# A change to a kernel

A Trainium2 kernel in raw Bass. Each change is traced through the code before it is run; then its result is given, and at the end why.

## The inputs

From the reference program:

~~~python
D_MODEL = 1024
BATCH = 1
SEQ = 256
DEPTH = 2
HEAD_DIM = 64
N_HEADS = D_MODEL // HEAD_DIM
D_FF = 4 * D_MODEL
DECAY_LORA = 64
AAA_LORA = 64
GATE_LORA = 160
N_SHIFT_MIX = 6
BLOCK_Q = 128
N_A_LAYERS = DEPTH // 2
N_B_LAYERS = DEPTH - N_A_LAYERS
NORM_EPS = 1e-6
GN_EPS = 64e-5
N_MIXERS = 2
NEG = -1e30
D_FF_2 = 4 * D_MODEL
RET_HEADS = 4
RET_DK = D_MODEL // RET_HEADS
RET_DV = 2 * RET_DK
RET_CHUNK = 128
RET_THETA = 10000.0
RET_IN = 2 * RET_HEADS * RET_DK + 2 * RET_HEADS * RET_DV
MOBA_HEADS = 8
MOBA_DH = D_MODEL // MOBA_HEADS
MOBA_BLOCK = 256
MOBA_TOPK = 3
MOBA_QCHUNK = 8
ROPE_THETA = 500000.0
ROPE_DIM = MOBA_DH // 4
MOBA_IN = 3 * MOBA_HEADS * MOBA_DH
_drawn_inputs = setup_inputs
def setup_inputs(seed=0):
    out = dict(first_inputs(seed))
    for name, value in second_inputs(seed + 1).items():
        if name != "x":
            out[name + "_2"] = value
    return out
def setup_inputs(seed=0):
    import zlib
    import numpy as np
    out = dict(_drawn_inputs(seed))
    spreads = {}
    factors = {'rwkv_w1': 8.0,
     'rwkv_w2': 8.0,
     'rwkv_a0': 2.977,
     'rwkv_a1': 3.052,
     'rwkv_a2': 3.171,
     'rwkv_k_k': 4.025,
     'rwkv_lnx_w': 2.787,
     'rwkv_lnx_b': 5.155,
     'kv_norm_g': 2.99,
     'k_norm_g': 5.84,
     'attn_norm_g': 5.918,
     'q_norm_g': 6.089,
     'ln_mlp_post_1_2': 2.787,
     'ln_mix_post_1_2': 2.904}
    for name, (base, spread) in spreads.items():
        noise = np.random.default_rng([zlib.crc32(name.encode()), seed]).standard_normal(out[name].shape)
        drawn = base * np.exp(spread * noise) if base else spread * noise
        out[name] = __import__('jax').numpy.asarray(drawn.astype(out[name].dtype))
    for name, factor in factors.items():
        out[name] = (out[name] * factor).astype(out[name].dtype)
    return out
~~~

## The kernel

This version passes the check below. Parts that the changes do not touch are left out, as marked.

~~~python
from contextlib import ExitStack
import numpy as np
import concourse.bass as bass
from concourse import mybir
F32 = mybir.dt.float32
F32R = mybir.dt.float32r
ACT = mybir.ActivationFunctionType
ALU = mybir.AluOpType
AXX = mybir.AxisListType.X
P = 128
D = 1024
T = 256
FF = 4096
MT = T // P
KT = D // P
RAW_RING, SPLIT_RING = 4, 2
UK, UN = 4, 512
# ... lines 18 to 25 left out
GEMMS = [("k", 8, 2), ("v", 8, 2), ("r", 8, 2), ("rwo", 8, 2), ("mlp0", 0, 0),
# ... lines 27 to 32 left out
MLP_STEPS = FF // UN
MLP_UNITS = 4 * MLP_STEPS
def plan():
    u0, chunk0, u, g = {}, {}, 0, 0
    readers = []
    for name, kt, nn in GEMMS:
        u0[name], chunk0[name] = u, g
        if kt == 0:
            u += MLP_UNITS
            continue
        readers += [READER[name]] * nn
        u += nn * kt // UK
# ... lines 45 to 50 left out
U0, CHUNK0, READ_COUNT, UNITS = plan()
# ... lines 52 to 55 left out
TURNS = [("rwkv", "rwkv_norm_g", 8, True, 0), ("rwo", None, 8, False, 0), ("mlp0", "mlp_norm_g0", 8, True, 0),
# ... lines 57 to 60 left out
TI = {t[0]: i for i, t in enumerate(TURNS)}
def turn_counts():
    turned, split, normed, b, s, n = [], [], [], 0, 0, 0
    for name, _, kt, norm, _ in TURNS:
# ... lines 65 to 67 left out
        b += kt // 2
        s += kt // 2 if name != "rwkv" else 0
        n += 1 if norm else 0
    return turned, split, normed
TURNED0, SPLIT0, NORM0 = turn_counts()
RESIDUALS = {"rwkv": 0, "mlp0": 4, "kv": 8, "mlp1": 12, "ret": 16, "mlp2": 20, "moba": 24, "mlp3": 28}
RESIDUALS_AFTER_POST = [20, 24, 28, 32]
def constants():
    f = np.float32
    i = np.arange(P)
    c = {"ident": np.eye(P, dtype=f)}
# ... lines 79 to 113 left out
CONST_KEEP = ["ident", "pair_masks", "first_mask", "level_masks", "head_window", "head_blocks", "head_halves", "causal"]
def build(nc, a, out):
    with ExitStack() as ctx:
        def sb(name, shape, dt=F32):
            return ctx.enter_context(nc.sbuf_tensor(name, shape, dt))
        def sem(name):
            return ctx.enter_context(nc.semaphore(name))
        X = sb("X", [P, MT, D])
# ... lines 122 to 129 stand in the diff
        small = sb("small", [P, 128])
        att_nmax = sb("att_nmax", [P, 4, MT])
        att_sum = sb("att_sum", [P, NH, MT])
        ret_sums = sb("ret_sums", [P, RET_H * MT])
        NA = 24320
        arena = sb("arena", [P, NA])
        psum = [ctx.enter_context(nc.psum_tensor(f"bank{i}", [P, 512], F32)) for i in range(8)]
        def at(off, *dims):
            n = int(np.prod(dims))
            assert off + n <= NA, (off, dims)
            v = arena[:, off:off + n]
            names = "abcd"[:len(dims)]
            if len(dims) == 1:
                return v
            return v.rearrange(f"p ({' '.join(names)}) -> p {' '.join(names)}", **dict(zip(names, dims)))
# ... lines 145 to 147 left out
        def bank_kt(b):
            return psum[b][:, :].rearrange("p (a t) -> p a t", a=2)
        norm_ss = small[:, 18:22].rearrange("p (m n) -> p m n", m=2)
        norm_ms, norm_rstd = small[:, 2:4], small[:, 4:6]
        norm_sd = small[:, 6:8]
        post_ss = small[:, 8:12].rearrange("p (m n) -> p m n", m=2)
        post_ms, post_sd, post_rstd = small[:, 12:14], small[:, 14:16], small[:, 16:18]
        eps_col = small[:, 22:23]
        bonus = small[:, 32:64]
# ... lines 157 to 163 stand in the diff
        w2s, a2s, g2a, g2b = at(10496, D), at(11520, D), at(12544, D), at(13568, D)
        rT, kT, V, G = at(14592, KT, T), at(16640, KT, T), at(18688, MT, D), at(20736, MT, D)
        tw, ta, sga, sgb = at(22784, T), at(23040, T), at(23296, T), at(23552, T)
        k16 = kT.rearrange("p k (c t) -> p (k c) t", c=2)
        sT, aT, lwT = at(0, KT, T), at(2080, KT, T), at(4128, KT, T)
        LW = P + 1
# ... lines 170 to 174 left out
        Y = at(0, MT, D)
# ... lines 176 to 179 left out
        PADS = [[at(1024, 2, 4, P), at(15408, 2, 4, P)],
                [raw[:, 2].rearrange("p (a s) (h t) -> p a s h t", a=2, h=4)[:, 1], at(15408, 2, 4, P)]]
# ... lines 182 to 184 left out
        BONUS = raw[:, 2].rearrange("p k (a t) -> p (k a) t", a=2)
        YQ = raw[:, 2, 0]
        LNROW = raw[:, 3].rearrange("p (i k) n -> p i (k n)", i=2)
        ones, mids = at(24064, P), small[:, 104:120].unsqueeze(2)
        SPREAD = at(23040, KT, P)
        fK, fKP, fV, fQ = at(0, KT, T), at(8240, NH, T), at(12336, MT, D), at(14384, KT, T)
# ... lines 191 to 195 left out
        fO, fCAUSAL = at(22192, MT, D), at(7200, 384)
        rDEC, rCOS, rSIN = at(0, RET_H, T), at(1024, T), at(1280, T)
        rQ, rK = at(1536, RET_H, 2, T), at(7168, RET_H, 2, T)
        rV, rG = at(9216, MT, 2 * D), at(13312, MT, 2 * D)
# ... lines 200 to 203 left out
        PTMP = at(22272, 2, MT, UN)
        mQ, mCOS, mSIN, mSWAP, mCAUSAL = at(0, KT, T), at(2048, T), at(2304, T), at(2560, ROPE), at(2592, 384)
        mTMP, mTMP2 = at(2976, 2, T), at(3488, 2, T)
        mK, mV = at(7168, KT, T), at(9216, MT, D)
        mL, mE, mPT = at(11264, 2, 384), at(12032, 2, 384), at(12800, 2, 384)
        mO = at(13568, MT, D)
        raw_landed = [sem(f"raw_landed{i}") for i in range(RAW_RING)]
        hi_done, lo_done, unit_used = sem("hi_done"), sem("lo_done"), sem("unit_used")
        acc_read = {"act": sem("acc_read_act"), "dve": sem("acc_read_dve")}
        spread_in = sem("spread_in")
        x_in = [sem(f"x_in{i}") for i in range(4)]
        ident_in, const_in, vecs_in, lora_in = sem("ident_in"), sem("const_in"), sem("vecs_in"), sem("lora_in")
        lnrow_in, fox_in, ret_in, moba_in = sem("lnrow_in"), sem("fox_in"), sem("ret_in"), sem("moba_in")
        post_in, out_done = sem("post_in"), sem("out_done")
        ss_done, ms_done, sd_done, rstd_done, xn_ready = (sem(n) for n in (
            "ss_done", "ms_done", "sd_done", "rstd_done", "xn_ready"))
        xn_act = sem("xn_act")
        turned, turned_hi, turned_lo, hT_ready = sem("turned"), sem("turned_hi"), sem("turned_lo"), sem("hT_ready")
# ... lines 222 to 229 stand in the diff
        lw_ready, centred, exps_ready, sq_ready, sums_ready, sums_ms, sums_sd, rn_ready, rn_spread, spread_read = (
            sem(n) for n in ("lw_ready", "centred", "exps_ready", "sq_ready", "sums_ready", "sums_ms", "sums_sd",
                             "rn_ready", "rn_spread", "spread_read"))
        bonus_prod, bonus_sum, bonus_read, prepared, rho_ready, scale_ready = (sem(n) for n in (
            "bonus_prod", "bonus_sum", "bonus_read", "prepared", "rho_ready", "scale_ready"))
        padded, pair_prod, pair_masked, first_ready, first_turned, inv_ready, half_prod, half_masked, step_prod, \
            rhs_prod, rhs_ready, sa_prod, sa_ready, y_prod, y_ready, keys_turned, keys_ready, state_prod, \
            state_ready = (sem(n) for n in (
# ... lines 238 to 240 left out
        kappa_ready, cleared = sem("kappa_ready"), sem("cleared")
        doubled, inv_prod, inv_doubled = sem("doubled"), sem("inv_prod"), sem("inv_doubled")
        y_centred, y_squared, gn_ms, gn_sd, y_done, gate_ready = (sem(n) for n in (
            "y_centred", "y_squared", "gn_ms", "gn_sd", "y_done", "gate_ready"))
        f_prod, f_z, f_abs, f_ln, negc_ready, zeroed, bias_in = (sem(n) for n in (
            "f_prod", "f_z", "f_abs", "f_ln", "negc_ready", "zeroed", "bias_in"))
        logits, masked, maxed, expd, e_turned, pt_ready, av_prod, att_out = (sem(n) for n in (
            "logits", "masked", "maxed", "expd", "e_turned", "pt_ready", "av_prod", "att_out"))
        rope_swapped, rope_cos, roped = sem("rope_swapped"), sem("rope_cos"), sem("roped")
        rotated, scores, decayed, ret_prod, ret_ss, ret_ms, ret_sd, ret_out = (sem(n) for n in (
            "rotated", "scores", "decayed", "ret_prod", "ret_ss", "ret_ms", "ret_sd", "ret_out"))
        block = ctx.enter_context(nc.Block())
        def raw_full(u):
            return 16 * (u // RAW_RING + 1)
        @block.sync
        def _(sp):
            def load_unit(name, u, row):
                if u >= RAW_RING:
                    sp.wait_ge(lo_done, u - RAW_RING + 1)
                sp.dma_start(raw[:, u % RAW_RING].rearrange("p k n -> p (k n)"), a["w_" + name][row])\
                    .then_inc(raw_landed[u % RAW_RING], 16)
            for q in range(4):
                m, f = q % 2, q // 2
                sp.dma_start(X[:, m, f * UN:(f + 1) * UN], a["x"][:, m, f * UN:(f + 1) * UN]).then_inc(x_in[q], 16)
            sp.dma_start(vecs[:, :, :].rearrange("p v k -> p (v k)"), a["vecs"]).then_inc(vecs_in, 16)
            sp.dma_start(ident[:, :], a["ident"]).then_inc(ident_in, 16)
            load_unit("k", 0, 0)
            load_unit("k", 1, 1)
            for n, dst in (("w1", w1s), ("a1", a1s), ("g1", g1s)):
                sp.dma_start(dst.rearrange("p k n -> p (k n)"), a[n]).then_inc(lora_in, 16)
            for n, dst, k in (("w2", w2s, LORA), ("a2", a2s, LORA), ("g2a", g2a, P), ("g2b", g2b, GATE - P)):
                sp.dma_start(dst[0:k, :], a[n]).then_inc(lora_in, 16)
            for n in CONST_KEEP[1:-1]:
                sp.dma_start(keep[n][:, :], a[n]).then_inc(const_in, 16)
            for name, kt, nn in GEMMS:
                if kt:
                    for i in range(nn * kt // UK):
                        u = U0[name] + i
                        if name == "rwo" and i == 2:
                            sp.wait_ge(gn_ms, 4)
                        if name == "rwo" and i == 3:
                            sp.wait_ge(gate_ready, 4)
# ... lines 283 to 300 stand in the diff
                sp.dma_start(out[0, m * P:(m + 1) * P, h * UN:(h + 1) * UN], X[:, m, h * UN:(h + 1) * UN])\
                    .then_inc(out_done, 16)
            sp.wait_ge(out_done, 64)
        @block.scalar
        def _(act):
            done = [0]
            def hi_unit(u):
                act.wait_ge(raw_landed[u % RAW_RING], raw_full(u))
                if u >= SPLIT_RING:
                    act.wait_ge(unit_used, u - SPLIT_RING + 1)
                act.activation(whi[:, u % SPLIT_RING], raw[:, u % RAW_RING], ACT.Copy).then_inc(hi_done, 1)
            def hi_upto(n):
                while done[0] < min(n, UNITS):
                    hi_unit(done[0])
                    done[0] += 1
            def norm(name):
                n = NORM0[TI[name]]
                for q in range(4):
# ... lines 319 to 325 left out
                    act.activation(JUNK[:, m], X[:, m, f * UN:(f + 1) * UN], ACT.Square,
# ... lines 327 to 330 left out
                for f in range(2):
                    s = slice(f * UN, (f + 1) * UN)
                    act.activation(XN[:, 1, s], X[:, 1, s], ACT.Copy, scale=norm_rstd[:, 1:2]).then_inc(xn_act, 1)
            def fetch(func):
                act.activation(small[:, 0:1], eps_col, func)
            def turn_hi(name, banks=None):
                i = TI[name]
                _, g, kt, _, half = TURNS[i]
                for b in banks or range(kt // 2):
                    act.wait_ge(turned, TURNED0[i] + b + 1)
                    src = bank_kt(4 + b % 4)
                    if g is None:
                        act.activation(XH[:, half * KT + 2 * b:half * KT + 2 * b + 2], src, ACT.Copy)\
                            .then_inc(turned_hi, 1)
                        continue
                    for j in range(2):
                        k = 2 * b + j
                        ins = act.activation(XH[:, half * KT + k], src[:, j], ACT.Copy, scale=gain(g, k))
                    ins.then_inc(turned_hi, 1)
            def read_chunk(name, n, put, ahead=False):
                g, kt = CHUNK0[name] + n, dict((q[0], q[1]) for q in GEMMS)[name]
                ue = U0[name] + (n + 1) * kt // UK
                hi_upto(ue + 1)
                act.wait_ge(unit_used, ue)
                if ahead:
                    hi_upto(ue + 2)
                for j in range(2):
                    put(n, j, psum[(g % 2) * 2 + j]).then_inc(acc_read["act"], 1)
            def by_feature(dst):
                return lambda n, j, b: act.activation(
                    dst[:, 4 * n + 2 * j:4 * n + 2 * j + 2], b[:, :].rearrange("p (a t) -> p a t", a=2), ACT.Copy)
# ... lines 362 to 392 stand in the diff
                    if i == 2 and n == 1:
                        fetch(ACT.Sqrt)
                    hi_upto(u_of(n) + 1)
                    act.wait_ge(unit_used, u_of(n))
                    for m in range(MT):
                        if n:
# ... lines 399 to 409 left out
            def attention(a0, heads, L, E, PT, name):
                for h in range(heads + 1):
                    if h < heads:
# ... lines 413 to 415 left out
                        for m in range(MT):
# ... lines 417 to 421 left out
                    if h == 4:
                        hi_upto(U0[name] + 2)
                    if h >= 1:
# ... lines 425 to 428 left out
                        act.activation(PT[:, g % 2], psum[2 + g % 2][:, 0:384], ACT.Copy).then_inc(pt_ready, 1)
# ... lines 430 to 432 left out
            hi_upto(1)
            for b in range(4):
                act.wait_ge(turned, b + 1)
                for j in range(2):
                    k = 2 * b + j
                    ins = act.activation(hT[:, k], bank_kt(4 + b)[:, j], ACT.Copy, scale=gain("rwkv_norm_g", k))
                ins.then_inc(hT_ready, 1)
            for b in range(4):
                if b == 2:
                    hi_upto(2)
                act.wait_ge(first_mixed, b + 1)
                act.activation(XH[:, 2 * b:2 * b + 2], XM[0][:, 2 * b:2 * b + 2], ACT.Copy).then_inc(first_hi, 1)
            def mix_to_hi(order, half):
                act.wait_ge(mixed, order)
                act.activation(XH[:, half * KT:(half + 1) * KT], XM[order % 2], ACT.Copy).then_inc(mix_hi, 1)
            hi_upto(3)
# ... lines 449 to 455 left out
            act.activation(ta[0:LORA, :], psum[5][0:LORA, 0:T], ACT.Copy).then_inc(lora1_act, 1)
# ... lines 457 to 460 left out
            hi_upto(U0["v"] + 4)
            for q, (dst, bias) in enumerate(((sT, "w0"), (aT, "a0"))):
                for b in range(4):
                    act.wait_ge(lora2, 4 * q + b + 1)
                    for j in range(2):
                        ins = act.activation(dst[:, 2 * b + j], bank_kt(4 + b)[:, j], ACT.Sigmoid,
                                             bias=gain(bias, 2 * b + j))
                    ins.then_inc(lora2_read, 1)
                if q == 0:
                    act.wait_ge(lora2_read, 4)
                    act.wait_ge(mix_lo, 2)
                    act.activation(lwT, sT, ACT.Copy, scale=-float(np.exp(-0.5))).then_inc(lw_ready, 1)
            hi_upto(U0["r"] + 1)
# ... lines 474 to 480 left out
            for b in range(4):
                act.wait_ge(lora2, 8 + b + 1)
                act.activation(G[:, b // 2, (b % 2) * UN:(b % 2 + 1) * UN], psum[4 + b][:, :], ACT.Copy)\
# ... lines 484 to 489 left out
            def group_norm(r):
                act.wait_ge(y_centred, r + 1)
                act.activation(YQ, Y[:, r // 2, (r % 2) * UN:(r % 2 + 1) * UN], ACT.Square).then_inc(y_squared, 1)
                act.wait_ge(gn_ms, r + 1)
                act.activation(gn_var, gn_var, ACT.Sqrt).then_inc(gn_sd, 1)
            for r in range(4):
# ... lines 496 to 503 left out
                if r == 0:
                    act.wait_ge(bonus_sum, 1)
                    act.activation(bonus, psum[7][:, 0:32], ACT.Copy).then_inc(bonus_read, 1)
                for l in range(2):
                    act.wait_ge(rhs_prod, 2 * r + l + 1)
                    act.activation(SA[l], psum[6 + l][:, 0:256], ACT.Copy, scale=-1.0).then_inc(rhs_ready, 1)
                for l in range(2):
                    act.wait_ge(sa_prod, 2 * r + l + 1)
                    act.activation(SA[l], psum[6 + l][:, 0:256], ACT.Copy).then_inc(sa_ready, 1)
# ... lines 513 to 564 left out
            hi_upto(U0["rv"])
# ... lines 566 to 569 left out
            def head_rms(h):
                for m in range(MT):
# ... lines 572 to 577 left out
            hi_upto(U0["reo"] + 2)
# ... lines 579 to 583 left out
            hi_upto(U0["reo"] + 3)
# ... lines 585 to 588 left out
            mlp(2)
            post_norm(1, lambda n: U0["mlp2"] + MLP_UNITS - 1 + n, 2)
# ... lines 591 to 604 left out
            mlp(3)
            post_norm(3, lambda n: U0["mlp3"] + MLP_UNITS - 1 + n, 2)
        @block.vector
        def _(dve):
            done = [0]
# ... lines 610 to 614 left out
            def lo_unit(u):
                dve.wait_ge(hi_done, u + 1)
                dve.tensor_tensor(wlo[:, u % SPLIT_RING], raw[:, u % RAW_RING],
                                  whi[:, u % SPLIT_RING].bitcast(F32), ALU.subtract).then_inc(lo_done, 1)
            def lo_upto(n):
                while done[0] < min(n, UNITS):
                    lo_unit(done[0])
                    done[0] += 1
            def norm(name):
                n = NORM0[TI[name]]
                dve.wait_ge(ss_done, 4 * (n + 1))
                dve.tensor_tensor(norm_ms, norm_ss[:, :, 0], norm_ss[:, :, 1], ALU.add).then_inc(ms_done, 1)
# ... lines 627 to 629 left out
                for f in range(2):
                    s = slice(f * UN, (f + 1) * UN)
                    dve.tensor_scalar(XN[:, 0, s], X[:, 0, s], norm_rstd[:, 0:1], None, ALU.mult).then_inc(xn_ready, 1)
            def turn_lo(name, banks=None):
                i = TI[name]
                _, g, kt, _, half = TURNS[i]
                for b in banks or range(kt // 2):
                    dve.wait_ge(turned_hi, SPLIT0[i] + b + 1)
                    src = bank_kt(4 + b % 4)
                    k = half * KT + 2 * b
                    if g is None:
                        dve.tensor_tensor(XL[:, k:k + 2], src, XH[:, k:k + 2].bitcast(F32), ALU.subtract)\
                            .then_inc(turned_lo, 1)
                        continue
                    for j in range(2):
                        ins = dve.scalar_tensor_tensor(XL[:, k + j], src[:, j], gain(g, 2 * b + j),
                                                       XH[:, k + j].bitcast(F32), ALU.mult, ALU.subtract)
                    ins.then_inc(turned_lo, 1)
            def residual_chunks(name):
                for n in range(2):
                    g, kt = CHUNK0[name] + n, 8
                    ue = U0[name] + (n + 1) * kt // UK
                    lo_upto(ue + 1)
                    dve.wait_ge(unit_used, ue)
                    for m in range(MT):
# ... lines 655 to 680 stand in the diff
                    for n in range(2):
                        dve.wait_ge(unit_used, b + MLP_UNITS - 1 + n)
                        for m in range(MT):
                            x = X[:, m, n * UN:(n + 1) * UN]
                            dve.tensor_tensor(x, x, psum[2 + 2 * n + m][:, :], ALU.add).then_inc(residual, 1)
            def post_norm(i, ue, bank0, row):
                if i % 2 == 0:
                    dve.wait_ge(post_in, 16 * (i + 2))
                def gained(n, m):
                    dve.wait_ge(pss_done, 4 * i + 2 * n + m + 1)
                    dve.tensor_tensor(PTMP[:, n, m], psum[bank0 + 2 * n + m][:, :], POST[:, row, n * UN:(n + 1) * UN],
                                      ALU.mult).then_inc(ptmp_done, 1)
                lo_upto(ue)
                gained(0, 0)
                gained(0, 1)
                lo_upto(ue + 1)
                gained(1, 0)
                dve.wait_ge(pss_done, 4 * (i + 1))
                dve.tensor_tensor(post_ms, post_ss[:, :, 0], post_ss[:, :, 1], ALU.add).then_inc(pms_done, 1)
# ... lines 700 to 703 left out
                for n in range(2):
                    for m in range(MT):
                        x = X[:, m, n * UN:(n + 1) * UN]
                        dve.scalar_tensor_tensor(x, PTMP[:, n, m], post_rstd[:, m:m + 1], x, ALU.mult, ALU.add)\
                            .then_inc(residual, 1)
                dve.wait_ge(residual, RESIDUALS_AFTER_POST[i])
            def head_sums(i, scale, eps):
                r = rn if i == 0 else frn
                dve.wait_ge(sums_ready, i + 1)
                dve.tensor_scalar(r, psum[4][:, 0:T], scale, eps, ALU.mult, ALU.add).then_inc(sums_ms, 1)
# ... lines 714 to 717 left out
            def att_norm(a0, g, dh, O):
                per = 512 // (MT * dh)
# ... lines 720 to 724 left out
                src = psum[6 + g % 2][:, :].rearrange("p (h m d) -> p m h d", h=per, m=MT)
                for m in range(MT):
# ... lines 727 to 730 left out
            def attention(a0, heads, scale, L, CAUSAL, dh, O, name):
                per = 512 // (MT * dh)
                for h in range(heads + 4):
                    if h < heads:
# ... lines 735 to 737 left out
                        dve.scalar_tensor_tensor(L[:, h % 2], psum[h % 2][:, 0:384], scale, CAUSAL,
                                                 ALU.mult, ALU.add).then_inc(masked, 1)
                        dve.wait_ge(masked, a0 + h + 1)
                        for m in range(MT):
# ... lines 742 to 745 left out
                    if h == 5:
                        lo_upto(U0[name] + 2)
# ... lines 748 to 755 left out
            lo_upto(1)
            def mix_tiles(order, mu, ks):
                for k in ks:
                    ins = dve.scalar_tensor_tensor(XM[order % 2][:, k], xxT[:, k], gain(f"mu{mu}", k), hT[:, k],
                                                   ALU.mult, ALU.add)
# ... lines 761 to 763 left out
            def mix_to_lo(j, order, half):
                dve.wait_ge(mix_hi, j)
                s = slice(half * KT, (half + 1) * KT)
                dve.tensor_tensor(XL[:, s], XM[order % 2], XH[:, s].bitcast(F32), ALU.subtract).then_inc(mix_lo, 1)
            def first_to_lo(b):
                dve.wait_ge(first_hi, b + 1)
                s = slice(2 * b, 2 * b + 2)
                dve.tensor_tensor(XL[:, s], XM[0][:, s], XH[:, s].bitcast(F32), ALU.subtract).then_inc(first_lo, 1)
# ... lines 772 to 810 left out
            dve.tensor_tensor(Lx, Lx, mids.broadcast_to((P, 2 * KT, LW)), ALU.subtract).then_inc(centred, 1)
# ... lines 812 to 823 left out
            dve.scalar_tensor_tensor(kT, sqT, 1.0, kT, ALU.add, ALU.mult).then_inc(prepared, 1)
# ... lines 825 to 852 left out
            def group_norm(r, part):
# ... lines 854 to 862 left out
                elif part == 2:
                    dve.wait_ge(y_squared, r + 1)
                    step(dve.tensor_reduce(gn_var, YQ.rearrange("p (h d) -> p h d", h=8), AXX, ALU.add))
                    dve.tensor_scalar(gn_var, gn_var, 1.0 / HD, GN_EPS, ALU.mult, ALU.add).then_inc(gn_ms, 1)
# ... lines 867 to 876 left out
            for r in range(4):
                c = r // 2
                for l in range(2):
# ... lines 880 to 892 left out
                    dve.tensor_tensor(TT_[l], TT_[l], ident4, ALU.add).then_inc(first_ready, 1)
                if r == 0:
                    lo_upto(U0["rwo"] + 2)
                for i in range(6):
# ... lines 897 to 904 left out
                    elif i == 0:
                        dve.wait_ge(kappa_ready, 1)
                        dve.wait_ge(lo_done, U0["rwo"])
# ... lines 908 to 912 left out
                    for l in range(2):
                        n = 12 * r + 2 * i + l
                        if i < 5:
                            dve.wait_ge(inv_prod, 10 * r + 2 * i + l + 1)
                            dve.tensor_tensor(TI_[l], TI_[l], psum[2 + l][:, :].rearrange("p (h s) -> p h s", h=4),
                                              ALU.subtract).then_inc(inv_doubled, 1)
                        dve.wait_ge(step_prod, n + 1)
                        dve.tensor_tensor(TT_[l], TT_[l], psum[4 + l][:, :].rearrange("p (h s) -> p h s", h=4),
                                          ALU.subtract).then_inc(doubled, 1)
# ... lines 922 to 959 left out
            dve.tensor_scalar(fz[0:NH, :], psum[5][0:NH, 0:T], fbias[0:NH, :], None, ALU.add).then_inc(f_z, 1)
# ... lines 961 to 982 left out
            mlp(1, True)
# ... lines 984 to 988 left out
            for i, (name, dst) in enumerate((("rq", rQ), ("rk", rK))):
                for n in range(2):
                    g = CHUNK0[name] + n
                    ue = U0[name] + 2 * (n + 1)
                    lo_upto(ue + 1)
                    dve.wait_ge(unit_used, ue)
                    for j in range(2):
                        h, s = 2 * n + j, j
                        src = bank_kt((g % 2) * 2 + j)
# ... lines 998 to 1001 left out
                        dve.tensor_tensor(dst[:, h, 0], rA[s][:, 0], rB[s][:, 1], ALU.subtract)
                        dve.tensor_tensor(dst[:, h, 1], rB[s][:, 0], rA[s][:, 1], ALU.add).then_inc(rotated, 1)
                        if j == 0:
                            lo_upto(ue + 2)
            lo_upto(U0["reo"])
# ... lines 1007 to 1014 left out
            def head_norm(h):
                dve.wait_ge(ret_ss, 2 * h + 2)
                s = ret_sums[:, 2 * h:2 * h + 2]
                dve.tensor_scalar(s, s, 1.0 / RET_DV, NORM_EPS, ALU.mult, ALU.add).then_inc(ret_ms, 1)
# ... lines 1019 to 1022 left out
                for m in range(MT):
# ... lines 1024 to 1027 left out
            for h in range(3):
                decay(h + 1)
                if h == 0:
                    lo_upto(U0["reo"] + 2)
# ... lines 1032 to 1035 left out
            lo_upto(U0["reo"] + 3)
# ... lines 1037 to 1040 left out
            mlp(2, False)
            post_norm(1, U0["mlp2"] + MLP_UNITS, 2, 1)
# ... lines 1043 to 1045 left out
            def rope(i, name, src, b):
                s = slice(2 * b, 2 * b + 2)
# ... lines 1048 to 1050 left out
                step(dve.tensor_tensor(mTMP[0:ROPE], bank_kt(4 + b)[0:ROPE],
# ... lines 1052 to 1054 left out
                dve.tensor_tensor(x, mTMP[0:ROPE], mTMP2[0:ROPE], ALU.add).then_inc(roped, 1)
                dve.wait_ge(roped, 4 * i + b + 1)
            for i, (name, src, after) in enumerate((("mq", mQ, "mk"), ("mk", mK, "mv"))):
                lo_upto(U0[after] + 3)
                rope(i, name, src, 0)
                rope(i, name, src, 1)
                lo_upto(U0[after] + 4)
                rope(i, name, src, 2)
                rope(i, name, src, 3)
            lo_upto(U0["mo"] + 1)
            attention(NH, MOBA_H, MOBA_D ** -0.5, mL, mCAUSAL, MOBA_D, mO, "mo")
            post_norm(2, U0["mo"] + 4, 0, 0)
            norm("mlp3")
            turn_lo("mlp3")
            mlp(3, False)
            post_norm(3, U0["mlp3"] + MLP_UNITS, 2, 1)
# ... lines 1071 to 1083 stand in the diff
            pool.wait_ge(prepared, 2)
            pool.wait_ge(exps_ready, 2)
            pool.tensor_tensor(k16, k16, E2[:, :, 1:LW], ALU.mult).then_inc(kappa_ready, 1)
            pool.wait_ge(kappa_ready, 1)
            pool.wait_ge(prepared, 3)
            def pads(gi):
                c, p0 = gi // 4, 2 * (gi % 4)
# ... lines 1091 to 1097 left out
            def gate(r):
                c, cols, n = r // 2, slice((r % 2) * UN, (r % 2 + 1) * UN), 3 * r
# ... lines 1100 to 1107 left out
                pool.tensor_tensor(v, v, LNROW[:, 1, cols], ALU.add).then_inc(pool_step, 1)
# ... lines 1109 to 1117 left out
            pool.wait_ge(lo_done, U0["rwo"])
# ... lines 1119 to 1123 left out
                if r < 3:
                    pads(2 * r + 2)
                    pads(2 * r + 3)
                gate(r)
            squares(0)
            pool.dma_start(wf.rearrange("p k n -> p (k n)"), a["wf"]).then_inc(fox_in, 16)
# ... lines 1130 to 1136 stand in the diff
                pool.dma_start(fQ2[f][HD * (1 - f):HD * (1 - f) + 1].rearrange("p k t -> p (k t)"), a["ones_row"])\
                    .then_inc(bias_in, 16)
            pool.wait_ge(negc_ready, 1)
            for f in range(2):
                pool.dma_start(fKP[HD * (1 - f):HD * (1 - f) + 1, f:NH:2, :], negc[8 * f:8 * f + 8, :])\
                    .then_inc(bias_in, 16)
# ... lines 1143 to 1156 left out
        def _(pe):
            def turn(name, src, banks=None):
                i = TI[name]
                kt = TURNS[i][2]
                for b in banks or range(kt // 2):
                    if b >= 4:
                        pe.wait_ge(turned_lo, SPLIT0[i] + b - 3)
                    for j in range(2):
                        for m in range(MT):
                            k = 2 * b + j
                            ins = pe.transpose(psum[4 + b % 4][:, j * T + m * P:j * T + (m + 1) * P],
                                               src[:, m, k * P:(k + 1) * P], ident[:, :])
                    ins.then_inc(turned, 1)
            def norm_turn(name):
                for f in range(2):
                    pe.wait_ge(xn_ready, 2 * NORM0[TI[name]] + f + 1)
                    pe.wait_ge(xn_act, 2 * NORM0[TI[name]] + f + 1)
                    turn(name, XN, (2 * f, 2 * f + 1))
            def passes(out_, x, w, xs, ws, start, stop_=False):
                (xh, xl), (wh, wl) = x, w
                pe.matmul(out_, xh[xs], wh[ws], start=start, stop=False)
                pe.matmul(out_, xh[xs], wl[ws], start=False, stop=False)
                return pe.matmul(out_, xl[xs], wh[ws], start=False, stop=stop_)
            def chunk(name, n, form, half=0, kts=KT, ready=None):
# ... lines 1181 to 1184 left out
                for kg in range(kts // UK):
                    u = U0[name] + n * (kts // UK) + kg
                    pe.wait_ge(lo_done, u + 1)
                    s = u % SPLIT_RING
                    for k in range(UK):
                        kt = kg * UK + k
                        if ready is not None and n == 0 and kt % 2 == 0:
                            ready(kt // 2)
                        first, last = kt == 0, kt == kts - 1
                        x = half * KT + kt
                        if form == "token":
                            for m in range(MT):
                                ins = passes(psum[(g % 2) * 2 + m][:, :], (XH, XL), (whi, wlo),
                                             (slice(None), x, slice(m * P, (m + 1) * P)),
                                             (slice(None), s, k), first, last)
                        else:
                            for f in range(UK):
                                o = psum[(g % 2) * 2 + f // 2][:, (f % 2) * T:(f % 2 + 1) * T]
                                ins = passes(o, (whi, wlo), (XH, XL),
                                             (slice(None), s, k, slice(f * P, (f + 1) * P)),
                                             (slice(None), x), first and f % 2 == 0, last and f % 2 == 1)
                    ins.then_inc(unit_used, 1)
# ... lines 1207 to 1266 stand in the diff
                    ins = pe.matmul(psum[4][:, 0:T], keep["head_window"][:, 14 - 2 * p:14 - 2 * p + P], sq[:, p],
                                    start=(p == 0), stop=(p == KT - 1))
                ins.then_inc(sums_ready, 1)
            def head_spread(i, r):
                pe.wait_ge(rn_ready, i + 1)
                pe.wait_ge(spread_in, 16 if i == 0 else 32)
# ... lines 1273 to 1277 left out
            def attention(a0, heads, dh, q_of, k_of, E, PT, V_, name, O):
                per = 512 // (MT * dh)
                def head_logits(h):
                    if h >= 2:
                        pe.wait_ge(masked, a0 + h - 1)
                    for m in range(MT):
# ... lines 1284 to 1288 left out
                for h in range(heads + 3):
# ... lines 1290 to 1292 left out
                    if 0 <= g < heads:
# ... lines 1294 to 1296 left out
                        for s in range(3):
                            ins = pe.transpose(psum[2 + g % 2][:, s * P:(s + 1) * P], E[:, g % 2, s * P:(s + 1) * P],
                                               ident[:, :])
# ... lines 1300 to 1304 left out
                    if g >= 0:
# ... lines 1306 to 1308 left out
                        o = psum[6 + (g // per) % 2][:, (g % per) * MT * dh:(g % per + 1) * MT * dh]
# ... lines 1310 to 1317 left out
            def att_ready(a0, name, O):
                def ready(b):
# ... lines 1320 to 1322 left out
                    pe.wait_ge(turned_lo, SPLIT0[TI[name]] + b + 1)
                return ready
            pe.wait_ge(ident_in, 16)
            norm_turn("rwkv")
            def lora_in1(order, w, n, bank):
                for k in range(KT):
                    ins = pe.matmul(psum[bank][0:min(n, P), 0:T], w[:, k, 0:min(n, P)], XM[order % 2][:, k],
                                    start=(k == 0), stop=(k == KT - 1))
                if n > P:
                    for k in range(KT):
                        ins = pe.matmul(psum[bank + 1][0:n - P, 0:T], w[:, k, P:n], XM[order % 2][:, k],
                                        start=(k == 0), stop=(k == KT - 1))
                ins.then_inc(lora1, 1)
            chunk("k", 0, "feature", 0, ready=lambda b: pe.wait_ge(first_lo, b + 1))
# ... lines 1337 to 1342 left out
            chunk("v", 0, "token", 1, ready=lambda b: pe.wait_ge(mix_lo, 1))
# ... lines 1344 to 1367 left out
            chunk("r", 0, "feature", 0, ready=lambda b: pe.wait_ge(mix_lo, 2))
# ... lines 1369 to 1480 left out
            def rwo_ready(b):
# ... lines 1482 to 1484 left out
                pe.wait_ge(turned_lo, b + 1)
# ... lines 1486 to 1490 left out
            pe.wait_ge(turned_lo, SPLIT0[TI["attn"]])
# ... lines 1492 to 1494 left out
            chunk("fq", 0, "feature", 1, ready=lambda b: pe.wait_ge(turned_lo, SPLIT0[TI["fo"]]))
# ... lines 1496 to 1548 left out
            def reo_ready(b):
# ... lines 1550 to 1552 left out
                pe.wait_ge(turned_lo, SPLIT0[TI["reo"]] + b + 1)
# ... lines 1554 to 1586 left out
def pack_mlp(w_in, w_out):
    up, down = pack(w_in), pack(w_out)
# ... lines 1589 to 1638 left out
~~~

## The check

Each version is built for the chip and then run in the instruction-level simulator with its race detector on. The run must end, and the outputs must be finite and agree with the reference within bounds. A version can fail by a data race, a semaphore race, a deadlock, NaN or inf, wrong values, a read of memory that it has not written, or a refusal by the build. The simulator fills memory that was never written with NaN and refuses most reads of bytes that still belong to an earlier tile.

## Change 1, to the kernel above

~~~diff
--- before.py
+++ after.py
@@ -122,8 +122,8 @@
         raw = sb("raw", [P, RAW_RING, UK, UN])
         whi = sb("whi", [P, SPLIT_RING, UK, UN], F32R)
         wlo = sb("wlo", [P, SPLIT_RING, UK, UN], F32R)
-        XH = sb("XH", [P, 2 * KT, T], F32R)
-        XL = sb("XL", [P, 2 * KT, T], F32R)
+        XHL = sb("XHL", [P, 2 * KT, 2, T], F32R)
+        XH, XL = XHL[:, :, 0], XHL[:, :, 1]
         vecs = sb("vecs", [P, len(VECS), KT])
         keep = {n: sb(f"c_{n}", list(a[n].shape)) for n in CONST_KEEP if n != "causal"}
         ident = keep["ident"]
@@ -157,7 +157,8 @@
         state_scale = small[:, 64:72]
         gn_mean, gn_var = small[:, 72:80], small[:, 88:96]
         XN, JUNK = at(4096, MT, D), at(6144, 2, UN)
-        RELU = at(8240, MT, UN)
+        UPL, UPZ, HID = at(8240, 2, T), at(8752, 2, T), at(9264, 2, T)
+        UP_BANK = [0, 1, 6, 7]
         hT, xxT = at(0, KT, T), at(2048, KT, T)
         XM = [at(6144, KT, T), at(4096, KT, T)]
         w1s, a1s, g1s = at(8192, KT, LORA), at(8704, KT, LORA), at(9216, KT, GATE)
@@ -222,8 +223,8 @@
         residual, eps_ready = sem("residual"), sem("eps_ready")
         pss_done, pms_done, psd_done, ptmp_done = (sem(n) for n in (
             "pss_done", "pms_done", "psd_done", "ptmp_done"))
-        relu_done, square_done, h_turned, h_hi, h_lo = (sem(n) for n in (
-            "relu_done", "square_done", "h_turned", "h_hi", "h_lo"))
+        up_done, up_low, up_sum, square_done, h_hi, h_lo = (sem(n) for n in (
+            "up_done", "up_low", "up_sum", "square_done", "h_hi", "h_lo"))
         dve_step, pool_step = sem("dve_step"), sem("pool_step")
         first_mixed, first_hi, first_lo, mixed, mix_hi, mix_lo, lora1, lora1_act, lora2, lora2_read = (sem(n) for n in (
             "first_mixed", "first_hi", "first_lo", "mixed", "mix_hi", "mix_lo", "lora1", "lora1_act", "lora2", "lora2_read"))
@@ -283,18 +284,8 @@
                         if u >= 2:
                             load_unit(name, u, i)
                     continue
-                b = U0[name]
-                for i in range(2):
-                    load_unit(name, b + i, i)
-                with sp.Fori(1, MLP_STEPS) as j:
-                    for i in range(UK):
-                        slot = (i - 2) % RAW_RING
-                        sp.wait_ge(lo_done, j * 4 + (b - 2 + i - RAW_RING + 1))
-                        sp.dma_start(raw[:, slot].rearrange("p k n -> p (k n)"),
-                                     a["w_" + name][bass.ds(j * 4 + (i - 2), 1)].rearrange("u p n -> (u p) n"))\
-                            .then_inc(raw_landed[slot], 16)
-                for i in range(MLP_UNITS - 2, MLP_UNITS):
-                    load_unit(name, b + i, i)
+                for i in range(MLP_UNITS):
+                    load_unit(name, U0[name] + i, i)
             for i in range(4):
                 m, h = i % 2, i // 2
                 sp.wait_ge(residual, 28 + i + 1)
@@ -362,31 +353,33 @@
             def by_token(dst, func=ACT.Copy):
                 return lambda n, j, b: act.activation(dst[:, j, n * UN:(n + 1) * UN], b[:, :], func)
             def mlp(i):
-                b, name = U0[f"mlp{i}"], f"mlp{i}"
-                s0 = MLP_STEPS * i
-                def relu(bank):
-                    for m in range(MT):
-                        act.activation(RELU[:, m], psum[bank + m][:, :], ACT.Relu).then_inc(relu_done, 1)
-                def hidden_hi(q, k0=KT):
-                    for k in range(2):
-                        act.wait_ge(h_turned, 2 * q + k + 1)
-                        act.activation(XH[:, k0 + 2 * k:k0 + 2 * k + 2], bank_kt(6 + k), ACT.Copy).then_inc(h_hi, 1)
-                hi_upto(b + 3)
-                act.wait_ge(unit_used, b + 2)
-                relu(2)
-                with act.Fori(1, MLP_STEPS) as j:
-                    for n in range(1, UK + 1):
-                        slot = (n - 2) % RAW_RING
-                        act.wait_ge(raw_landed[slot], (j + (b // RAW_RING + (1 if n >= 2 else 0))) * 16)
-                        act.wait_ge(unit_used, j * 4 + (b - 2 + n - SPLIT_RING + 1))
-                        act.activation(whi[:, slot % SPLIT_RING], raw[:, slot], ACT.Copy).then_inc(hi_done, 1)
-                        if n == 1:
-                            hidden_hi(j + (s0 - 1))
-                        if n == 3:
-                            act.wait_ge(unit_used, j * 4 + b)
-                            relu(0)
-                done[0] = b + MLP_UNITS - 1
-                hidden_hi(s0 + MLP_STEPS - 1, KT + 4)
+                b, t0 = U0[f"mlp{i}"], 4 * MLP_STEPS * i
+                def low_half(t):
+                    if t % 4 < 3:
+                        act.wait_ge(up_done, (t0 + t) // 4 * 3 + t % 4 + 1)
+                    else:
+                        act.wait_ge(unit_used, b + (t - 3 if t > 3 else 2))
+                    if t0 + t >= 2:
+                        act.wait_ge(up_sum, t0 + t - 1)
+                    act.activation(UPL[:, t % 2], psum[UP_BANK[t % 4]][:, T:2 * T], ACT.Copy).then_inc(up_low, 1)
+                def hidden_hi(t):
+                    act.wait_ge(square_done, t0 + t + 1)
+                    act.activation(XH[:, KT + t % 8], HID[:, t % 2], ACT.Copy).then_inc(h_hi, 1)
+                hi_upto(b + 2)
+                for j in range(MLP_STEPS):
+                    ua = b + (4 * j - 2 if j else 0)
+                    hi_upto(ua + 3)
+                    low_half(4 * j)
+                    low_half(4 * j + 1)
+                    low_half(4 * j + 2)
+                    hi_upto(ua + 4)
+                    low_half(4 * j + 3)
+                    hidden_hi(4 * j)
+                    hidden_hi(4 * j + 1)
+                    hidden_hi(4 * j + 2)
+                    hidden_hi(4 * j + 3)
+                    if j:
+                        hi_upto(ua + 6)
                 hi_upto(b + MLP_UNITS)
             def post_norm(i, u_of, bank0):
                 for n in range(2):
@@ -655,26 +648,30 @@
                         x = X[:, m, n * UN:(n + 1) * UN]
                         dve.tensor_tensor(x, x, psum[(g % 2) * 2 + m][:, :], ALU.add).then_inc(residual, 1)
             def mlp(i, plain):
-                b = U0[f"mlp{i}"]
-                s0 = MLP_STEPS * i
-                def hidden_lo(q, k0=KT):
-                    for k in range(2):
-                        dve.wait_ge(h_hi, 2 * q + k + 1)
-                        s = slice(k0 + 2 * k, k0 + 2 * k + 2)
-                        dve.tensor_tensor(XL[:, s], bank_kt(6 + k), XH[:, s].bitcast(F32), ALU.subtract)\
-                            .then_inc(h_lo, 1)
+                b, t0 = U0[f"mlp{i}"], 4 * MLP_STEPS * i
+                def full_sum(t):
+                    dve.wait_ge(up_low, t0 + t + 1)
+                    if t0 + t >= 2:
+                        dve.wait_ge(square_done, t0 + t - 1)
+                    dve.tensor_tensor(UPZ[:, t % 2], psum[UP_BANK[t % 4]][:, 0:T], UPL[:, t % 2], ALU.add)\
+                        .then_inc(up_sum, 1)
+                def hidden_lo(t):
+                    dve.wait_ge(h_hi, t0 + t + 1)
+                    dve.tensor_tensor(XL[:, KT + t % 8], HID[:, t % 2], XH[:, KT + t % 8].bitcast(F32), ALU.subtract)\
+                        .then_inc(h_lo, 1)
                 lo_upto(b + 2)
-                with dve.Fori(1, MLP_STEPS) as j:
-                    for n in range(UK):
-                        slot = (n - 2) % RAW_RING
-                        dve.wait_ge(hi_done, j * 4 + (b - 2 + n + 1))
-                        dve.tensor_tensor(wlo[:, slot % SPLIT_RING], raw[:, slot],
-                                          whi[:, slot % SPLIT_RING].bitcast(F32), ALU.subtract).then_inc(lo_done, 1)
-                        if n == 1:
-                            hidden_lo(j + (s0 - 1))
-                done[0] = b + MLP_UNITS - 2
-                lo_upto(b + MLP_UNITS - 1)
-                hidden_lo(s0 + MLP_STEPS - 1, KT + 4)
+                for j in range(MLP_STEPS):
+                    ua = b + (4 * j - 2 if j else 0)
+                    lo_upto(ua + 3)
+                    full_sum(4 * j)
+                    full_sum(4 * j + 1)
+                    full_sum(4 * j + 2)
+                    lo_upto(ua + 4)
+                    full_sum(4 * j + 3)
+                    for f in range(UK):
+                        hidden_lo(4 * j + f)
+                    if j:
+                        lo_upto(ua + 6)
                 lo_upto(b + MLP_UNITS)
                 if plain:
                     lo_upto(b + MLP_UNITS + 1)
@@ -1071,13 +1068,12 @@
         @block.gpsimd
         def _(pool):
             def squares(i):
-                s0 = MLP_STEPS * i
-                def one(q):
-                    for m in range(MT):
-                        pool.wait_ge(relu_done, 2 * q + m + 1)
-                        pool.tensor_tensor(RELU[:, m], RELU[:, m], RELU[:, m], ALU.mult).then_inc(square_done, 1)
-                with pool.Fori(0, MLP_STEPS) as j:
-                    one(j + s0)
+                for t in range(4 * MLP_STEPS * i, 4 * MLP_STEPS * (i + 1)):
+                    pool.wait_ge(up_sum, t + 1)
+                    if t >= 2:
+                        pool.wait_ge(h_lo, t - 1)
+                    pool.scalar_tensor_tensor(HID[:, t % 2], UPZ[:, t % 2], 0.0, UPZ[:, t % 2], ALU.max, ALU.mult)\
+                        .then_inc(square_done, 1)
             pool.wait_ge(const_in, 16 * (len(CONST_KEEP) - 2))
             pool.wait_ge(lora2, 12)
             pool.dma_start(SPREAD.rearrange("p k f -> p (k f)"), a["head_spread"]).then_inc(spread_in, 16)
@@ -1130,7 +1126,7 @@
             pool.dma_start(fbias[0:NH, :], a["f_bias"]).then_inc(fox_in, 16)
             pool.dma_start(fCAUSAL, a["causal"]).then_inc(fox_in, 16)
             pool.dma_start(SPREAD.rearrange("p k f -> p (k f)"), a["head_spread"]).then_inc(spread_in, 16)
-            pool.wait_ge(h_lo, 2 * MLP_STEPS)
+            pool.wait_ge(h_lo, 4 * MLP_STEPS)
             pool.memset(fKP, 0.0).then_inc(zeroed, 1)
             pool.wait_ge(spread_read, 12)
             for f in range(2):
@@ -1207,60 +1203,45 @@
             def split_ready(name):
                 return lambda b: pe.wait_ge(turned_lo, SPLIT0[TI[name]] + b + 1)
             def mlp(i):
-                b, name = U0[f"mlp{i}"], f"mlp{i}"
-                s0 = MLP_STEPS * i
-                def up(u, bank, kg, ready=False):
-                    for k in range(UK):
-                        kt = kg * UK + k
-                        if ready and kt % 2 == 0:
-                            pe.wait_ge(turned_lo, SPLIT0[TI[name]] + kt // 2 + 1)
-                        for m in range(MT):
-                            ins = passes(psum[bank + m][:, :], (XH, XL), (whi, wlo),
-                                         (slice(None), kt, slice(m * P, (m + 1) * P)), (slice(None), u, k),
-                                         kt == 0, kt == KT - 1)
+                b, name, t0 = U0[f"mlp{i}"], f"mlp{i}", 4 * MLP_STEPS * i
+                def up(u, j, kg):
+                    pe.wait_ge(lo_done, u + 1)
+                    for f in range(UK):
+                        t = 4 * j + f
+                        bank = psum[UP_BANK[f]]
+                        if kg == 0 and t >= 4:
+                            pe.wait_ge(up_sum, t0 + t - 3)
+                        for k in range(UK):
+                            kt = kg * UK + k
+                            if t == 0 and kt % 2 == 0:
+                                pe.wait_ge(turned_lo, SPLIT0[TI[name]] + kt // 2 + 1)
+                            ws = (slice(None), u % SPLIT_RING, k, slice(f * P, (f + 1) * P))
+                            pe.matmul(bank[:, :], whi[ws], XHL[:, kt].rearrange("p h t -> p (h t)"),
+                                      start=(kt == 0), stop=False)
+                            ins = pe.matmul(bank[:, 0:T], wlo[ws], XH[:, kt], start=False, stop=(kt == KT - 1))
+                        if kg and f < UK - 1:
+                            ins.then_inc(up_done, 1)
                     ins.then_inc(unit_used, 1)
-                def hidden_turn(q):
-                    pe.wait_ge(square_done, q * 2 + 2)
-                    for k in range(2):
-                        for j in range(2):
-                            for m in range(MT):
-                                f = 2 * k + j
-                                ins = pe.transpose(psum[6 + k][:, j * T + m * P:j * T + (m + 1) * P],
-                                                   RELU[:, m, f * P:(f + 1) * P], ident[:, :])
-                        ins.then_inc(h_turned, 1)
-                def down(u, n, first, last, k0=KT):
+                def down(u, n, j):
+                    pe.wait_ge(lo_done, u + 1)
+                    if n == 0:
+                        pe.wait_ge(h_lo, t0 + 4 * (j + 1))
                     for k in range(UK):
                         for m in range(MT):
                             ins = passes(psum[2 + 2 * n + m][:, :], (XH, XL), (whi, wlo),
-                                         (slice(None), k0 + k, slice(m * P, (m + 1) * P)), (slice(None), u, k),
-                                         first and k == 0, last and k == UK - 1)
+                                         (slice(None), KT + 4 * (j % 2) + k, slice(m * P, (m + 1) * P)),
+                                         (slice(None), u % SPLIT_RING, k), j == 0 and k == 0,
+                                         j == MLP_STEPS - 1 and k == UK - 1)
                     ins.then_inc(unit_used, 1)
-                for kg in range(2):
-                    pe.wait_ge(lo_done, b + kg + 1)
-                    up(kg, 2, kg, True)
-                def body(j, first=False, last=False):
-                    if not first:
-                        pe.wait_ge(relu_done, (j + s0) * 2)
-                    pe.wait_ge(lo_done, j * 4 + (b - 1))
-                    up(0, 0, 0)
-                    hidden_turn(j + (s0 - 1))
-                    pe.wait_ge(lo_done, j * 4 + b)
-                    up(1, 0, 1)
-                    pe.wait_ge(h_lo, (j + s0) * 2)
-                    for n in range(2):
-                        pe.wait_ge(lo_done, j * 4 + (b + n + 1))
-                        if last and n == 1:
-                            hidden_turn(q_last)
-                        down(n, n, first, False)
-                q_last = s0 + MLP_STEPS - 1
-                body(1, first=True)
-                with pe.Fori(2, MLP_STEPS - 1) as j:
-                    body(j)
-                body(MLP_STEPS - 1, last=True)
-                pe.wait_ge(h_lo, 2 * (q_last + 1))
+                for j in range(MLP_STEPS):
+                    ua = b + (4 * j - 2 if j else 0)
+                    up(ua, j, 0)
+                    up(ua + 1, j, 1)
+                    if j:
+                        down(ua + 2, 0, j - 1)
+                        down(ua + 3, 1, j - 1)
                 for n in range(2):
-                    pe.wait_ge(lo_done, b + MLP_UNITS - 1 + n)
-                    down(n, n, False, True, KT + 4)
+                    down(b + MLP_UNITS - 2 + n, n, MLP_STEPS - 1)
             def head_sums(i, sq):
                 pe.wait_ge(sq_ready, i + 1)
                 for p in range(KT):
~~~

### Trace

1. The diff, hunk by hunk.
- XH and XL become interleaved views of one `XHL` [P, 16, 2, 256].
- `RELU` (8240..9264) becomes `UPL` 8240, `UPZ` 8752 and `HID` 9264..9776. `UP_BANK = [0, 1, 6, 7]` is added.
- Semaphores `relu_done` and `h_turned` go; `up_done`, `up_low`, `up_sum` come.
- The sync loads are unrolled over 32 units.
- ACT `mlp` gains `low_half` (PSUM columns 256:512 to UPL) and `hidden_hi` from HID.
- DVE `mlp` gains `full_sum` (PSUM 0:256 + UPL to UPZ) and `hidden_lo`.
- Pool `squares` becomes one fused max/mult per t, and the fKP memset threshold changes to `4 * MLP_STEPS`.
- PE `up` is now feature-major into banks 0, 1, 6, 7. The transposes of the hidden tile go; `down` keeps banks 2 to 5.

2. Do the XHL views hold the same data? The size is the same, 16·2·256 floats. XH[:, k] is 256 contiguous elements, and `XHL[:, kt].rearrange("p h t -> p (h t)")` is 512 contiguous elements, high half then low half. The matmul writes 512 fp32, one 2 KiB bank. The left half collects wh·xh, the right half wh·xl, and `wlo` × XH adds to the left half. `full_sum` adds the halves, giving the three products as before. The arithmetic holds.

3. Accumulation bits. At kt 0, `start=True` covers the whole bank, and both halves are written by that matmul. The Trainium skill's page on PSUM says a first matmul clears the bits of the whole bank in the written quadrants. Each bank holds one group at a time, so no other group is harmed. The closing `stop` covers only 0:T, but that page says last_mm has no observable effect.

4. Counts of the new semaphores. `up_done` rises 3 times per step (kg 1, f 0..2). ACT waits `(t0+t)//4*3 + t%4 + 1`: t 0,1,2 want 1,2,3; t 4 wants 4; t 30 wants 24. For t%4 = 3 it waits on `unit_used`: t=3 wants b+2 (units b, b+1 done); t=7 wants b+4 (units b+2, b+3 done); t=31 wants b+28, with ua = b+26. These agree.

5. Ring reuse. UPL[t%2] is rewritten after `up_sum` t0+t-1, that is after sum t-2 has read it. UPZ waits for `square_done` of t-2, and HID waits for `h_lo` of t-2. XH slots KT+t%8 at t=8 were read by down(j=0); square 8 depends on up(j=2), which PE issues after that down, and matmuls complete in program order. All close.

6. Deadlock? Step 0: ACT hi_upto(b+3) needs unit_used b+1, which PE gives after kg 0. DVE full_sum(2) wants square_done 1, full_sum(3) wants 2. Square t=2 wants h_lo 1, which follows full_sum(3) on DVE, but full_sum(3) needs only the first two squares. Middle step j=1: ua=b+2, and hi_upto(ua+6) stops at b+8, whose last unit needs unit_used b+7 = up(j=2) kg 0, first needing up_sum for t=4..7, done earlier. Last j=7: ua+6 = b+32 = b+MLP_UNITS. No cycle is found.

7. Arena: HID adds 9264..9776. fKP covers it (8240..12336), and its memset waits for `h_lo` 32, the last read of HID in mlp0. rV and mV (9216) are written by the later GEMMs and consumed before the residual turn of the following mlp. Definitions in the omitted arena lines cannot be checked.

8. Pool's operands HID and UPZ are in SBUF, so no PSUM rule is met. The Trainium skill does not say whether `scalar_tensor_tensor` is refused on this engine.

9. Reuse of banks 0, 1, 6, 7 between steps. For t >= 4 at kg 0, PE waits `up_sum` t0+t-3, the sum of t-4. That sum followed `up_low` t-4, so both readers are finished. This covers every step but j=0.

10. What guards the first writes at j=0? `if kg == 0 and t >= 4` skips them. Banks 0 and 1 were last the residual GEMM's; the normalised tile follows those reads through `xn_ready`. Banks 6 and 7 were last written by `turn`: `psum[4 + b % 4]` with b=2 and b=3. Their readers are ACT `turn_hi` (`src = bank_kt(4 + b % 4)`) and then DVE `turn_lo`, which raise `turned_lo` to SPLIT0+3 and SPLIT0+4.

11. Which waits does PE pass before f=2? First lo_done b+1. At f=0, t=0, kg=0, kt runs 0..3, so it waits for SPLIT0+1 and SPLIT0+2. f=1 waits for nothing. f=2 then issues `pe.matmul(bank[:, :], ..., start=True)` on bank 6, with SPLIT0+3 not waited for. The waits for +3 and +4 sit at kt 4 and 6, in kg=1, after f=2 and f=3 have already written banks 6 and 7.

12. Could lo_done b+1 imply the DVE reads? For mlp3, `post_norm(2, U0["mo"] + 4, ...)` runs `lo_upto(ue + 1)`, the first mlp unit, before `norm("mlp3")` and `turn_lo("mlp3")`. For mlp0, `residual_chunks` runs `lo_upto(ue + 1)` with ue = b. So that count is reached before the turn, and orders nothing. PE's own transposes precede the matmul but say nothing of the readers.

13. In the old code the first up went to banks 2 and 3, and bank 6 was written by `hidden_turn` only after both kg passes, hence after SPLIT0+4. Moving up onto banks 6 and 7 removed that distance. The write of bank 6 at j=0, f=2 is unordered with ACT's and DVE's reads of the turned tile b=2; bank 7 likewise with b=3. The PSUM page also calls a PE write against a reader in one bank and quadrant a collision. In usual timing the sixteen matmuls of f=0,1 may hide it, but no semaphore does.

14. Weighing: counts, ring reuse and arithmetic close. The fault met first is in mlp0, step 0, banks 6 and 7, and it recurs in every mlp. It is missing order whatever the timing, so a race report is expected before any wrong value is compared.

Verdict before the run: it fails with a data race (chance of passing: 12 in 100).

### Result

The version was refused by the build.

~~~text
ValueError: I-5006: Engine Pool is invalid for TensorScalarPtr instruction. Must be DVE. A scalar_tensor_tensor runs only on the Vector engine (DVE), and the compiler refuses the program. Use nc.vector.scalar_tensor_tensor
  line 1618, in kernel: build(nc, a, out)
  line 1068, in build: @block.gpsimd
  line 1124, in _: squares(0)
  line 1075, in squares: pool.scalar_tensor_tensor(HID[:, t % 2], UPZ[:, t % 2], 0.0, UPZ[:, t % 2], ALU.max, ALU.mult)\
~~~

## Trying a fix

The message comes from the build: `pool.scalar_tensor_tensor(HID[:, t % 2], ...)` in `squares` becomes a TensorScalarPtr instruction, which Pool cannot run. Change 1 put that fused max and multiply where `pool.tensor_tensor` had squared a tile already clipped by ACT. The first call, `squares(0)`, stops the build, so nothing was simulated. Pool needs a clipped operand and a plain multiply. DVE already writes `UPZ`, so it can clip it there, after waiting for its own sum, and raise a count for Pool. Squaring on DVE instead would reorder it around `h_lo`, since square 2 waits for a `hidden_lo` issued after four sums. Steps 10 and 11 of the trace name a separate missing order: at j=0 the writes of banks 6 and 7 need `turned_lo` at SPLIT0+3 and SPLIT0+4.

~~~diff
--- before.py
+++ after.py
@@ -224,6 +224,6 @@
         pss_done, pms_done, psd_done, ptmp_done = (sem(n) for n in (
             "pss_done", "pms_done", "psd_done", "ptmp_done"))
-        up_done, up_low, up_sum, square_done, h_hi, h_lo = (sem(n) for n in (
-            "up_done", "up_low", "up_sum", "square_done", "h_hi", "h_lo"))
+        up_done, up_low, up_sum, relu_done, square_done, h_hi, h_lo = (sem(n) for n in (
+            "up_done", "up_low", "up_sum", "relu_done", "square_done", "h_hi", "h_lo"))
         dve_step, pool_step = sem("dve_step"), sem("pool_step")
         first_mixed, first_hi, first_lo, mixed, mix_hi, mix_lo, lora1, lora1_act, lora2, lora2_read = (sem(n) for n in (
@@ -656,4 +656,6 @@
                     dve.tensor_tensor(UPZ[:, t % 2], psum[UP_BANK[t % 4]][:, 0:T], UPL[:, t % 2], ALU.add)\
                         .then_inc(up_sum, 1)
+                    dve.wait_ge(up_sum, t0 + t + 1)
+                    dve.tensor_scalar(UPZ[:, t % 2], UPZ[:, t % 2], 0.0, None, ALU.max).then_inc(relu_done, 1)
                 def hidden_lo(t):
                     dve.wait_ge(h_hi, t0 + t + 1)
@@ -1070,8 +1072,8 @@
             def squares(i):
                 for t in range(4 * MLP_STEPS * i, 4 * MLP_STEPS * (i + 1)):
-                    pool.wait_ge(up_sum, t + 1)
+                    pool.wait_ge(relu_done, t + 1)
                     if t >= 2:
                         pool.wait_ge(h_lo, t - 1)
-                    pool.scalar_tensor_tensor(HID[:, t % 2], UPZ[:, t % 2], 0.0, UPZ[:, t % 2], ALU.max, ALU.mult)\
+                    pool.tensor_tensor(HID[:, t % 2], UPZ[:, t % 2], UPZ[:, t % 2], ALU.mult)\
                         .then_inc(square_done, 1)
             pool.wait_ge(const_in, 16 * (len(CONST_KEEP) - 2))
@@ -1212,4 +1214,6 @@
                         if kg == 0 and t >= 4:
                             pe.wait_ge(up_sum, t0 + t - 3)
+                        if kg == 0 and t in (2, 3):
+                            pe.wait_ge(turned_lo, SPLIT0[TI[name]] + t + 1)
                         for k in range(UK):
                             kt = kg * UK + k
~~~

Pool keeps only `tensor_tensor`, a form the passing kernel used there. `relu_done` rises once per tile, so its counts match `squares`; `up_sum` still frees the bank and `UPL`, and `square_done` still guards `UPZ`. The added PE waits meet counts raised before DVE enters `mlp`, so no cycle appears. The remaining risks are one more semaphore, arena ranges in left-out lines under `HID`, and orders that no simulation has yet tested. Chance of passing: 77 in 100.

The patched version passed the check.

The run confirms that the patched version builds, ends, raises no race report and agrees with the reference; it was not run on a chip. The patch cures the refusal. It gives up the fused Pool operation: DVE clips `UPZ` in an extra instruction after waiting for its own sum. The added `turned_lo` waits follow from the printed lines, but no run tested them alone or showed the race they close. That their counts are raised before DVE enters `mlp` can be read only for `mlp3`; for the other three the `turn_lo` calls are in left-out lines, and there it rests on the run, which ended.

## Why change 1 failed

The rule that decides the case comes from the build message: a `scalar_tensor_tensor` runs only on the Vector engine. Shapes, counts and memory play no part, so the call would be refused at any t. Before the change ACT did the clipping with `ACT.Relu`, and Pool only multiplied `RELU[:, m]` by itself with `pool.tensor_tensor`, which the build accepts there. The value is kept by the split, since max(z, 0)·z equals max(z, 0)².

On a chip. The build refuses this version, so no program exists and nothing reaches a chip.

The trace in hindsight. Step 8 went wrong. It reached the line, then left open whether this engine accepts `scalar_tensor_tensor`, and the last step left the question out of its ranking. The print gave a warning: every other printed `scalar_tensor_tensor` is issued as `dve.scalar_tensor_tensor`, while the printed Pool compute calls are `tensor_tensor` and `memset`. That is a hint, not the rule, but a refusal at build comes before any race, so the verdict of a data race and the race report that step 14 expected were wrong.

Steps 10 to 13 argue that banks 6 and 7 are written at j=0 before the waits for SPLIT0+3 and SPLIT0+4. The printed lines support that, but no version with only that fault was run. The patched version waits for those counts before f=2 and f=3.

Step 6 misstates a count. At j=1 the last unit of `hi_upto(ua + 6)`, b+7, needs `unit_used` b+6, the second `down` of j=1, not b+7. Its conclusion of no cycle agrees with the run of the patched version.

To carry over. When a change introduces an instruction on an engine that did not issue it before, settle whether that engine accepts it before tracing any ordering; `scalar_tensor_tensor` is Vector only, so one repair, used here, is to clip on DVE and leave Pool a plain `tensor_tensor`, with a semaphore wait between the two.
